# A change to a kernel

A Trainium2 kernel in Tile for eight cores. Each change is traced through the code before it is run; then its result is given, and at the end why.

## The inputs

From the reference program:

~~~python
D_MODEL = 1024
BATCH = 1
SEQ = 512
DEPTH = 2
N_MIXERS = 2
CHUNK = 128
GMLP_WIDTH = 2 * D_MODEL
GMLP_GROUPS = 8
GMLP_GROUP_DIM = GMLP_WIDTH // GMLP_GROUPS
FOX_HEAD_DIM = 64
FOX_HEADS = D_MODEL // FOX_HEAD_DIM
FOX_WIDTH = FOX_HEADS * FOX_HEAD_DIM
Q_BLOCK = 128
D_FF = 4 * D_MODEL
N_GMLP = (DEPTH + 1) // 2
N_FOX = DEPTH // 2
RMS_EPS = 1e-6
LN_EPS = 1e-5
kernel_name = "hybrid_gmlp_fox_sqrelu_trunk"
_drawn_inputs = setup_float32
def setup_float32(seed: int = 0) -> dict:
    key = jax.random.key(0)
    ks = jax.random.split(key, 20)
    f32 = jnp.float32
    D, E, G, W, H, Dh = D_MODEL, GMLP_WIDTH, GMLP_GROUPS, FOX_WIDTH, FOX_HEADS, FOX_HEAD_DIM
    nrm = lambda k, shape, s: jax.random.normal(k, shape, f32) * s
    x = nrm(ks[0], (BATCH, SEQ, D), 1.0)
    gmlp_w_in = nrm(ks[1], (N_GMLP, D, 2 * E), D ** -0.5)
    gmlp_ln_g = 1.0 + nrm(ks[2], (N_GMLP, E), 0.02)
    gmlp_ln_b = nrm(ks[3], (N_GMLP, E), 0.02)
    gmlp_w_s = nrm(ks[4], (N_GMLP, G, CHUNK, CHUNK), CHUNK ** -0.5)
    gmlp_b_s = 1.0 + nrm(ks[5], (N_GMLP, G, CHUNK), 0.1)
    gmlp_w_out = nrm(ks[6], (N_GMLP, E, D), E ** -0.5)
    fox_w_in = nrm(ks[7], (N_FOX, D, 4 * W + H), D ** -0.5)
    fox_b_f = jnp.linspace(0.0, 4.0, H, dtype=f32)[None, :] + nrm(ks[8], (N_FOX, H), 0.1)
    fox_q_g = 1.0 + nrm(ks[9], (N_FOX, Dh), 0.02)
    fox_k_g = 1.0 + nrm(ks[10], (N_FOX, Dh), 0.02)
    fox_w_out = nrm(ks[11], (N_FOX, W, D), W ** -0.5)
    mix_norm_g = 1.0 + nrm(ks[12], (DEPTH, D), 0.02)
    mlp_norm_g = 1.0 + nrm(ks[13], (DEPTH, D), 0.02)
    mlp_w1 = nrm(ks[14], (DEPTH, D, D_FF), D ** -0.5)
    mlp_w2 = nrm(ks[15], (DEPTH, D_FF, D), D_FF ** -0.5)
    return {"x": x, "gmlp_w_in": gmlp_w_in, "gmlp_ln_g": gmlp_ln_g, "gmlp_ln_b": gmlp_ln_b,
            "gmlp_w_s": gmlp_w_s, "gmlp_b_s": gmlp_b_s, "gmlp_w_out": gmlp_w_out,
            "fox_w_in": fox_w_in, "fox_b_f": fox_b_f, "fox_q_g": fox_q_g, "fox_k_g": fox_k_g,
            "fox_w_out": fox_w_out, "mix_norm_g": mix_norm_g, "mlp_norm_g": mlp_norm_g,
            "mlp_w1": mlp_w1, "mlp_w2": mlp_w2}
def setup_float32(seed=0):
    import zlib
    import numpy as np
    out = dict(_drawn_inputs(seed))
    spreads = {}
    factors = {'gmlp_ln_g': 6.803,
     'gmlp_ln_b': 7.147,
     'fox_q_g': 8.0,
     'fox_k_g': 8.0,
     'mix_norm_g': 3.215}
    for name, (base, spread) in spreads.items():
        noise = np.random.default_rng([zlib.crc32(name.encode()), seed]).standard_normal(out[name].shape)
        drawn = base * np.exp(spread * noise) if base else spread * noise
        out[name] = __import__('jax').numpy.asarray(drawn.astype(out[name].dtype))
    for name, factor in factors.items():
        out[name] = (out[name] * factor).astype(out[name].dtype)
    return out
def setup_inputs():
    return {k: jnp.asarray(v).astype(jnp.bfloat16) for k, v in setup_float32(0).items()}
~~~

## The kernel

This version passes the check below.

~~~python
from concourse import bass, mybir
BF = mybir.dt.bfloat16
F32 = mybir.dt.float32
ALU = mybir.AluOpType
ACTF = mybir.ActivationFunctionType
AX = mybir.AxisListType
GROUPS = [list(range(8))]
NCH = 4
I32 = mybir.dt.int32
ALL8 = ("core_a", "core_b", "hbm")
def input_shard_spec():
    return {
        "gmlp_ln_g": (None, ALL8),
        "gmlp_ln_b": (None, ALL8),
        "gmlp_w_s": (None, ALL8, None, None),
        "gmlp_b_s": (None, ALL8, None),
        "gmlp_w_out": (None, ALL8, None),
        "fox_b_f": (None, ALL8),
        "fox_w_out": (None, ALL8, None),
        "mlp_w1": (None, None, ALL8),
        "mlp_w2": (None, ALL8, None),
    }
ORDER = (
    "A.0.1 Aq.1.0 A.1.1 Aq.0.0 Ax.0.0 Ax.1.0 B.0.0 CSP.0.0 A.2.1 Aq.2.0 Lg.0.0 Aq.3.0 B.1.0 A.3.0 Ax.2.0 "
    "Ax.3.0 L1a.0.0 C1.0.0 B.2.0 C1b.0.0 L1b.0.0 CST.0.0 C1.1.0 C1b.1.0 B.3.0 KW.9.1 L2a.0.0 KW.5.1 "
    "TB.0.0 C2.0.0 L2b.0.0 C2.1.0 C3.0.0 C3.1.0 C1.2.0 C1b.2.0 C1.3.0 C4.0.2 C2.2.0 C1b.3.0 C4.1.2 C2.3.0 "
    "C3.2.0 C3.3.0 R0.0.0 C4.2.2 R0.1.1 C4.3.0 S0.0.1 R0.2.1 LFa.0.0 M1.0.0 M1.1.0 M2.0.2 S0.1.1 S0.2.1 "
    "LFb.0.0 R1.0.3 M1.2.0 FWa.0.1 M2.1.2 S1.0.2 LFo.0.0 R0.3.0 FWb.0.0 Fm.0.1 M2.2.2 R1.1.3 F1a.0.1 "
    "F1.0.0 F1b.0.1 Fb.0.0 Fv.0.1 S1.1.2 Fq.0.0 R1.2.3 Fm.1.1 M1.3.0 KW.0.0 F1.1.0 F1a.1.0 F1b.1.1 "
    "L3a.0.0 Fd.0.0 Fb.1.0 Fv.1.1 Fd.1.0 Fq.1.0 M2.3.2 S0.3.0 S1.2.1 KW.7.0 KW.3.0 F2.0.1 Fe.0.0 F2.1.1 "
    "Fe.1.0 L3b.0.0 F30.0.0 F31.0.0 F30.1.0 R1.3.1 Fm.2.1 F4.0.2 Fr0.0.0 Fr1.0.0 Fr0.1.0 F1a.2.0 Frr.0.0 "
    "F31.1.0 F5.0.0 S1.3.2 W3a.0.3 F1.2.0 KW.1.0 F1b.2.1 Fm.3.1 KW.2.0 L4a.0.0 Fb.2.0 Fq.2.0 F1.3.0 "
    "F1a.3.0 L4b.0.0 Fd.2.0 Fr1.1.0 F1b.3.1 Fv.2.1 Fv.3.1 F6.0.0 Fq.3.0 Fb.3.0 Fe.2.0 Frr.1.0 KW.6.0 "
    "F2.2.0 Fd.3.0 F7.0.2 F4.1.3 F2.3.1 F30.2.0 F31.2.0 Fr0.2.0 Fr1.2.0 Fe.3.0 Frr.2.0 F5.1.0 F30.3.0 "
    "F31.3.0 KW.4.0 F6.1.1 R2.0.0 Fr1.3.0 F4.2.3 F7.1.1 F5.2.0 Fr0.3.0 Frr.3.0 F4.3.3 F6.2.1 W3b.0.1 "
    "S2.0.0 F5.3.0 R2.1.2 F7.2.0 F6.3.1 Nq.0.1 N1.0.0 S2.1.2 R2.2.3 Nr.0.0 Nq.1.1 F7.3.2 KW.8.0 N1.1.0 "
    "N2.0.2 R2.3.3 S2.2.2 Nr.2.0 Nr.1.0 R3.0.2 Nq.2.1 N2.1.2 S2.3.2 N1.2.0 R3.1.2 N1.3.0 Nq.3.1 OUT.0.0 "
    "N2.2.1 N2a.3.1 OUT.1.0 Nr.3.0 N2b.3.1 R3.2.1 R3a.3.1 R3b.3.0 OUT.2.0 OUTa.3.0 OUTb.3.0 "
)
def kernel(tc, ins, outs):
    nc = tc.nc
    V, S, G, PE, SY = nc.vector, nc.scalar, nc.gpsimd, nc.tensor, nc.sync
    out = outs[0]
    with (
        tc.sbuf_pool(name="w", bufs=1) as wp,
        tc.sbuf_pool(name="rx", bufs=1) as rp,
        tc.sbuf_pool(name="act", bufs=2) as ap_,
        tc.psum_pool(name="pa", bufs=1) as pa,
        tc.psum_pool(name="pb", bufs=1) as pb,
        tc.manual_schedule(),
    ):
        uid = [0]
        ring = [0, 0]
        def one(shape, dt, name):
            return wp.tile(shape, dt, name=name)
        def psa(shape, dt=F32):
            uid[0] += 1
            ring[0] += 1
            return pa.tile(shape, dt, name=f"pa{uid[0]}", tag=f"a{ring[0] % 4}")
        def psb(shape, dt=F32):
            uid[0] += 1
            ring[1] += 1
            return pb.tile(shape, dt, name=f"pb{uid[0]}", tag=f"b{ring[1] % 4}")
        def tmp(shape, dt, tag, bufs=2):
            uid[0] += 1
            return ap_.tile(shape, dt, name=f"{tag}{uid[0]}", tag=tag, bufs=bufs)
        mm = PE.matmul
        SYNC = mybir.DependencyInfo(mybir.DependencyClass.Sync, mybir.DependencyReason.DATA)
        xt = [one([128, 1024], BF, f"xt{c}") for c in range(NCH)]
        rows = one([128, 128], BF, "rows")
        warm = one([128, 2], F32, "warm")
        onesm = one([128, 128], BF, "onesm")
        V.memset(warm[:], 0.0)
        V.memset(onesm[:], 1.0 / 1024)
        gin = one([128, 8, 512], BF, "gin")
        gin_src = ins["gmlp_w_in"][0].rearrange("(k p) f -> p k f", p=128)
        SY.dma_start(out=xt[0][:], in_=ins["x"][0, 0:128, :])
        SY.dma_start(out=rows[0:16, :], in_=ins["mix_norm_g"].rearrange("i (k p) -> (i k) p", p=128))
        S.activation(warm[:, 1:2], warm[:, 0:1], ACTF.Gelu_apprx_tanh)
        SY.dma_start(out=xt[1][:], in_=ins["x"][0, 128:256, :])
        sp_pid = SY.partition_id()
        ac_pid = S.partition_id()
        for k0, n, eng, pid in ((4, 4, S, ac_pid), (0, 4, SY, sp_pid)):
            ks = slice(k0, k0 + n)
            for j in range(2):
                eng.dma_start(out=gin[:, ks, 256 * j : 256 * j + 256], in_=gin_src[:, ks, bass.ds(pid * 256 + 2048 * j, 256)])
        SY.dma_start(out=xt[2][:], in_=ins["x"][0, 256:384, :])
        SY.dma_start(out=xt[3][:], in_=ins["x"][0, 384:512, :])
        ws_raw = one([128, 128], BF, "ws_raw")
        SY.dma_start(out=ws_raw[:], in_=ins["gmlp_w_s"][0, 0])
        lng = one([128, 256], BF, "lng")
        lnb = one([128, 256], BF, "lnb")
        SY.dma_start(out=lng[:], in_=ins["gmlp_ln_g"][0].partition_broadcast(128))
        SY.dma_start(out=lnb[:], in_=ins["gmlp_ln_b"][0].partition_broadcast(128))
        SY.dma_start(out=rows[34:35, :], in_=ins["gmlp_b_s"][0])
        SY.dma_start(out=rows[16:32, :], in_=ins["mlp_norm_g"].rearrange("i (k p) -> (i k) p", p=128))
        for r, g in ((32, "fox_q_g"), (33, "fox_k_g")):
            SY.dma_start(out=rows[r : r + 1, :].rearrange("o (h d) -> o h d", h=2), in_=ins[g][0:1, :].unsqueeze(1).to_broadcast([1, 2, 64]))
        gout = one([128, 2, 1024], BF, "gout")
        gout_src = ins["gmlp_w_out"][0].rearrange("(k p) f -> p k f", p=128)
        w1 = [one([128, 8, 512], BF, f"w1_{i}") for i in range(2)]
        w2 = [one([128, 4, 1024], BF, f"w2_{i}") for i in range(2)]
        fw = one([128, 8, 514], BF, "fw")
        fout = one([128, 1024], BF, "fout")
        bf_bc = one([128, 2], BF, "bf_bc")
        fsrc = ins["fox_w_in"][0].rearrange("(k p) f -> p k f", p=128)
        last = {}
        def act(*args, **kw):
            last["act"] = S.activation(*args, **kw)
            return last["act"]
        def ld(o, i):
            d = SY.dma_start(out=o, in_=i)
            if "act" in last:
                tc.add_manual_dep(d.ins, last["act"].ins.name, SYNC, reason="pace the weight loads")
        def load_gout(c):
            for q in range(2):
                ld(gout[:, q], gout_src[:, q])
        def load_w1(i, h):
            sa = ins["mlp_w1"][i].rearrange("(k p) f -> p k f", p=128)
            for q in (2 * h, 2 * h + 1):
                ld(w1[i][:, 2 * q : 2 * q + 2, :], sa[:, 2 * q : 2 * q + 2, :])
        def load_w2(i, h):
            sb = ins["mlp_w2"][i].rearrange("(k p) f -> p k f", p=128)
            for q in (2 * h, 2 * h + 1):
                ld(w2[i][:, q], sb[:, q])
        def load_fw(h):
            if h == 0:
                ld(fw[:, :, 256:258], fsrc[:, :, bass.ds(sp_pid * 2 + 4096, 2)])
            ks = slice(4 * h, 4 * h + 4)
            for j in range(4):
                ld(fw[:, ks, 128 * j + j // 2 * 2 : 128 * j + j // 2 * 2 + 128], fsrc[:, ks, bass.ds(sp_pid * 128 + 1024 * j, 128)])
        def load_fo(c):
            ld(bf_bc[:], ins["fox_b_f"][0].partition_broadcast(128))
            ld(fout[:], ins["fox_w_out"][0])
        loads = dict(
            Lg=load_gout,
            L1a=lambda c: load_w1(0, 0),
            L1b=lambda c: load_w1(0, 1),
            L2a=lambda c: load_w2(0, 0),
            L2b=lambda c: load_w2(0, 1),
            LFa=lambda c: load_fw(0),
            LFb=lambda c: load_fw(1),
            LFo=load_fo,
            L3a=lambda c: load_w1(1, 0),
            L3b=lambda c: load_w1(1, 1),
            L4a=lambda c: load_w2(1, 0),
            L4b=lambda c: load_w2(1, 1),
        )
        ident = one([128, 128], BF, "ident")
        identf = one([128, 128], F32, "identf")
        trif = one([128, 128], BF, "trif")
        cmask = one([128, 128], BF, "cmask")
        mhalf = one([128, 8], F32, "mhalf")
        wsm = one([128, 128], BF, "wsm")
        qT = [one([128, 128], BF, f"qT{c}") for c in range(NCH)]
        G.memset(ident[:], 0.0)
        G.affine_select(out=ident[:], in_=ident[:], pattern=[[-1, 128]], compare_op=ALU.not_equal, fill=1.0, base=0, channel_multiplier=1)
        V.memset(trif[:], -1.0)
        V.memset(cmask[:], 0.0)
        V.memset(mhalf[:], -0.5)
        eps = one([128, 1], F32, "eps")
        V.memset(eps[:], 1e-6)
        V.tensor_copy(identf[:], ident[:])
        G.affine_select(out=trif[:], in_=trif[:], pattern=[[1, 128]], compare_op=ALU.is_ge, fill=0.0, base=0, channel_multiplier=-1)
        G.affine_select(out=cmask[:], in_=cmask[:], pattern=[[-1, 128]], compare_op=ALU.is_ge, fill=-1e30, base=0, channel_multiplier=1)
        dv_pid = V.partition_id()
        def keep_warm(n):
            spin = psa([128, 128])
            for _ in range(n):
                PE.matmul(spin[:], onesm[:], onesm[:], start=True, stop=True)
        keep_warm(24)
        cols = one([128, 40], F32, "cols")
        gmix0 = cols[:, 0:8]
        gmix1 = cols[:, 8:16]
        gmlp0 = cols[:, 16:24]
        gmlp1 = cols[:, 24:32]
        qg, kg, bs = cols[:, 32:33], cols[:, 33:34], cols[:, 34:35]
        def bc(ap2, shape):
            return ap2.unsqueeze(2).to_broadcast(shape)
        def bcm(ap2, shape):
            return ap2.unsqueeze(1).to_broadcast(shape)
        rs = {}
        ag = {}
        for s in range(4):
            for c in range(NCH):
                if (s, c) != (3, NCH - 1):
                    rs[s, c] = rp.tile([128, 8, 128], BF, name=f"rs{s}_{c}")
                    ag[s, c] = rp.tile([128, 1024], BF, name=f"ag{s}_{c}")
        rsh = [rp.tile([128, 8, 64], BF, name=f"rsh{q}") for q in range(2)]
        agh = [rp.tile([128, 8, 64], BF, name=f"agh{q}") for q in range(2)]
        st = [rp.tile([128, 8, 6], F32, name=f"st{c}") for c in range(NCH)]
        mr = {(s, c): rp.tile([128, 128], F32, name=f"mr{s}_{c}") for s in (1, 2) for c in range(NCH)}
        souts = [t[:] for t in (*rs.values(), *ag.values(), *st, *mr.values(), *rsh, *agh)]
        nsem = 34 + 3 * NCH
        xo = [one([128, 8, 16], F32, f"xo{c}") for c in range(NCH)]
        z = [one([128, 512], BF, f"z{c}") for c in range(NCH)]
        vt = [one([128, 128], BF, f"vt{c}") for c in range(NCH)]
        kT = one([128, 512], BF, "kT")
        cbn = one([128, 2, 512], F32, "cbn")
        wsT = one([128, 128], BF, "wsT")
        with tc.collective(replica_groups=GROUPS, shared_outs=souts, sems=nsem) as cc:
            sems = iter(cc.sems)
            def bcast(dst, src, pat, kind):
                sem = next(sems)
                inc = cc.remote_dma_broadcast_einops(dst, src, remote_sem=sem, **{kind: pat})
                cc.wait_inc(sem, inc, acquire=[dst])
            live = {}
            def cp(eng, o, i, scale=None):
                if eng == "a":
                    act(o, i, ACTF.Copy, **({} if scale is None else {"scale": scale}))
                elif scale is None:
                    V.tensor_copy(o, i)
                else:
                    V.tensor_scalar(o, i, scale, None, ALU.mult)
            PAIR = ("av", "va", "aa", "vv")
            def A(c, v):
                if c == 0:
                    ct = psa([128, 16], BF)
                    PE.transpose(ct[:], rows[0:16, :], ident[0:16, 0:16])
                    V.tensor_copy(cols[:, 0:16], ct[:])
                xps = psa([128, 4, 128], BF), psb([128, 4, 128], BF)
                for k in range(8):
                    PE.transpose(xps[k // 4][:, k % 4, :], xt[c][:, 128 * k : 128 * k + 128], ident[:])
                hT = tmp([128, 8, 128], BF, "hT", 3)
                V.tensor_tensor(hT[:, 0:4], xps[0][:], bc(gmix0[:, 0:4], [128, 4, 128]), ALU.mult)
                if v:
                    V.tensor_tensor(hT[:, 4:8], xps[1][:], bc(gmix0[:, 4:8], [128, 4, 128]), ALU.mult)
                else:
                    for k in range(4):
                        act(hT[:, 4 + k], xps[1][:, k], ACTF.Copy, scale=gmix0[:, 4 + k : 5 + k])
                live["hT", c] = hT, xps
                if c == 0:
                    keep_warm(12)
            def Aq(c, v):
                sq = tmp([128, 8, 128], BF, "snd2", 2)
                rstd = tmp([128, 1], F32, "rstdx", 4)
                act(sq[:].rearrange("p a b -> p (a b)"), xt[c][:], ACTF.Square, scale=1.0 / 32, accum_out=rstd[:])
                V.tensor_scalar(rstd[:], rstd[:], 1e-6, None, ALU.add)
                G.tensor_tensor(rstd[:], rstd[:], mhalf[:, 0:1], ALU.pow)
                live["rstd", c] = rstd
            def Ax(c, v):
                for q in range(2):
                    V.tensor_copy(xo[c][:, 4 * q : 4 * q + 4], live["hT", c][1][q][:, :, bass.ds(dv_pid * 16, 16)])
            def B(c, v):
                hT, rstd = live["hT", c][0], live["rstd", c]
                uv = psa([128, 512])
                for k in (4, 5, 6, 7, 0, 1, 2, 3):
                    mm(uv[:], hT[:, k, :], gin[:, k, :], start=(k == 4), stop=(k == 3))
                act(z[c][:], uv[:], ACTF.Gelu_apprx_tanh, scale=rstd[:])
                bst = tmp([128, 6], F32, "bst", 4)
                V.bn_stats(bst[:], z[c][:, 256:512])
                bcast(st[c][:], bst[:], "R p f -> S p R f", "repeat")
            def CSP(c, v):
                G.affine_select(out=wsm[:], in_=ws_raw[:], pattern=[[-1, 128]], compare_op=ALU.is_ge, fill=0.0, base=0, channel_multiplier=1)
            def CST(c, v):
                ct3 = psa([128, 36], BF)
                PE.transpose(ct3[:, 0:35], rows[0:35, :], ident[0:35, 0:35])
                V.tensor_copy(cols[:, 16:35], ct3[:, 16:35])
                V.tensor_scalar(qg, qg, 0.125, None, ALU.mult)
                wps = psa([128, 128], BF)
                PE.transpose(wps[:], wsm[:], ident[:])
                V.tensor_copy(wsT[:], wps[:])
            def evac_a2a(s, c, pA, pB, v):
                snd = tmp([128, 8, 8, 16], BF, "snd", 3)
                sv = snd[:].rearrange("p s d t -> p d s t")
                cp(PAIR[v][0], sv[:, 0:4], pA[:].rearrange("p d (s t) -> p d s t", s=8))
                cp(PAIR[v][1], sv[:, 4:8], pB[:].rearrange("p d (s t) -> p d s t", s=8))
                bcast(rs[s, c][:], snd[:].rearrange("p s d t -> p s (d t)"), "R p S f -> S p R f", "rearrange")
            def tree(s, c):
                t1 = tmp([128, 4, 128], BF, "t1", 1)
                V.tensor_tensor(t1[:], rs[s, c][:, 0:4], rs[s, c][:, 4:8], ALU.add)
                t2 = tmp([128, 2, 128], BF, "t2", 1)
                V.tensor_tensor(t2[:], t1[:, 0:2], t1[:, 2:4], ALU.add)
                y = tmp([128, 128], F32, "yv")
                V.tensor_tensor(y[:], t2[:, 0], t2[:, 1], ALU.add)
                return y[:]
            def reduce_rs(s, c, v):
                if v:
                    return tree(s, c).rearrange("p (d t) -> p d t", d=8)
                yp = psa([128, 128])
                for r in range(8):
                    mm(yp[:], ident[:], rs[s, c][:, r, :], start=(r == 0), stop=(r == 7))
                return yp[:].rearrange("p (d t) -> p d t", d=8)
            def send_x(s, c, a, b, op=ALU.add):
                h = tmp([128, 16, 8], BF, "h", 4)
                V.tensor_tensor(h[:].rearrange("p t d -> p d t"), a, b, op)
                bcast(ag[s, c][:].rearrange("p (r f) -> p r f", r=8), h[:].rearrange("p t d -> p (t d)"), "R p f -> S p R f", "repeat")
                return h
            def send_ms(s, c, h, v):
                m = tmp([128, 16], F32, "msend", 4)
                if v == 2:
                    ss = psa([128, 16, 8])
                    mm(ss[:], onesm[:], h[:], start=True, stop=True)
                    V.tensor_reduce(m[:], ss[:], AX.X, ALU.add)
                else:
                    ss = psa([128, 16])
                    for k in range(8):
                        mm(ss[:], onesm[:], h[:, :, k], start=(k == 0), stop=(k == 7))
                    cp("av"[v], m[:], ss[:])
                bcast(mr[s, c][:].rearrange("p (r t) -> p r t", r=8), m[:], "R p f -> S p R f", "repeat")
            def mean_sq(s, c, v):
                if v:
                    dst = tmp([128, 1], F32, "mcv", 4)
                    diag = tmp([128, 128], BF, "diag", 1)
                    V.tensor_tensor_reduce(diag[:], mr[s, c][:], identf[:], 1.0, 0.0, ALU.mult, ALU.add, dst[:])
                else:
                    dst = psa([128, 1])
                    mm(dst[:], mr[s, c][0:1, :], identf[0:1, 0:1], start=True, stop=True)
                return dst
            def rhs(s, c, k):
                return ag[s, c][:].rearrange("p (n d) -> p d n", d=8)[:, k]
            def C1(c, v):
                mv = tmp([128, 2], F32, "mv", 4)
                V.bn_aggr(mv[:], st[c][:].rearrange("p r f -> p (r f)"))
                rv = tmp([128, 1], F32, "rv", 4)
                V.tensor_scalar(rv[:], mv[:, 1:2], 1e-5, None, ALU.add)
                G.tensor_tensor(rv[:], rv[:], mhalf[:, 0:1], ALU.pow)
                live["mv", c] = mv, rv
            def C1b(c, v):
                v1 = tmp([128, 256], F32, "v1", 3)
                V.scalar_tensor_tensor(v1[:], z[c][:, 256:512], live["mv", c][0][:, 0:1], lng[:], ALU.subtract, ALU.mult)
                live["v1", c] = v1
            def C2(c, v):
                v1, rv = live["v1", c], live["mv", c][1]
                vn = tmp([128, 256], BF, "vn", 3)
                V.scalar_tensor_tensor(vn[:], v1[:], rv[:], lnb[:], ALU.mult, ALU.add)
                sp = psa([128, 256])
                mm(sp[:], wsT[:], vn[:], start=True, stop=True)
                live["sp", c] = sp
            def C3(c, v):
                o = tmp([128, 256], BF, "o")
                V.scalar_tensor_tensor(o[:], live["sp", c][:], bs, z[c][:, 0:256], ALU.add, ALU.mult)
                ops = psa([128, 2, 128], BF)
                for j in range(2):
                    PE.transpose(ops[:, j, :], o[:, 128 * j : 128 * j + 128], ident[:])
                oT = tmp([128, 2, 128], BF, "oT", 3)
                cp("av"[v], oT[:], ops[:])
                live["oT", c] = oT
            def C4(c, v):
                oT = live["oT", c]
                pp = [psb([128, 4, 128]) for _ in range(2)]
                for d in range(8):
                    for k in range(2):
                        mm(pp[d // 4][:, d % 4, :], gout[:, k, 128 * d : 128 * d + 128], oT[:, k, :], start=(k == 0), stop=(k == 1))
                evac_a2a(0, c, *pp, v)
            def R0(c, v):
                y = reduce_rs(0, c, v)
                V.tensor_tensor(xo[c][:], xo[c][:], y, ALU.add)
                send_x(0, c, xo[c][:], bc(gmlp0, [128, 8, 16]), ALU.mult)
                sq = tmp([128, 8, 16], BF, "sqo", 4)
                act(sq[:], xo[c][:], ACTF.Square)
                live["sq", c] = sq
            def S0(c, v):
                r2 = tmp([128, 16], F32, "r2", 4)
                if v:
                    ss = psa([128, 8, 16])
                    mm(ss[:], onesm[:], live["sq", c][:], start=True, stop=True)
                    V.tensor_reduce(r2[:], ss[:].rearrange("p d t -> p t d"), AX.X, ALU.add)
                    V.tensor_scalar(r2[:], r2[:], 1e-6, None, ALU.add)
                else:
                    ss = psa([128, 16])
                    for k in range(8):
                        mm(ss[:], onesm[:], live["sq", c][:, k, :], start=(k == 0), stop=(k == 7))
                    V.tensor_scalar(r2[:], ss[:], 1e-6, None, ALU.add)
                V.reciprocal(r2[:], r2[:])
                live["r2", c] = r2
            def fold(w, g, q, v):
                for j, eng in enumerate(("vvva", "vvaa", "aaaa", "vvvv")[v]):
                    k = 4 * q + j
                    cp(eng, w[:, k], w[:, k], g[:, k : k + 1])
            def FWb(c, v):
                fold(fw, gmix1, 1, v)
            def m1(s, i, c):
                hp = psa([128, 4, 128])
                for f in range(4):
                    for k in range(8):
                        mm(hp[:, f, :], w1[i][:, k, 128 * f : 128 * f + 128], rhs(s, c, k), start=(k == 0), stop=(k == 7))
                r = tmp([128, 8, 64], BF, "relu", 2)
                act(r[:].rearrange("p a b -> p (a b)"), hp[:].rearrange("p a b -> p (a b)"), ACTF.Relu)
                a = tmp([128, 4, 128], BF, "sqr", 3)
                rv = r[:].rearrange("p a b -> p (a b)")
                V.tensor_tensor(a[:].rearrange("p a b -> p (a b)"), rv, rv, ALU.mult)
                live["a", s, c] = a
            def M1(c, v):
                m1(0, 0, c)
            def N1(c, v):
                m1(2, 1, c)
            def M2(c, v):
                a = live["a", 0, c]
                pp = [psb([128, 4, 128]) for _ in range(2)]
                for d in range(8):
                    for k in range(4):
                        mm(pp[d // 4][:, d % 4, :], w2[0][:, k, 128 * d : 128 * d + 128], a[:, k, :], start=(k == 0), stop=(k == 3))
                evac_a2a(1, c, *pp, v)
            def R1(c, v):
                y = reduce_rs(1, c, v // 2)
                y2 = tmp([128, 8, 16], F32, "y2", 3)
                V.tensor_tensor(y2[:], y, bcm(live["r2", c][:], [128, 8, 16]), ALU.mult)
                h = send_x(1, c, y2[:], xo[c][:])
                square(c, h, v % 2)
                V.tensor_tensor(xo[c][:], xo[c][:], y2[:], ALU.add)
            def square(c, h, v):
                sq = tmp([128, 16, 8], BF, "sqh", 4)
                if v:
                    V.tensor_tensor(sq[:], h[:], h[:], ALU.mult)
                else:
                    act(sq[:], h[:], ACTF.Square)
                live["sqh", c] = sq
            def S1(c, v):
                send_ms(1, c, live["sqh", c], v)
            def S2(c, v):
                send_ms(2, c, live["sqh", c], v)
            def F1(c, v):
                pq = psa([128, 258])
                for k in range(8):
                    mm(pq[:], rhs(1, c, k), fw[:, k, 0:258], start=(k == 0), stop=(k == 7))
                pv = psa([128, 256])
                for k in range(8):
                    mm(pv[:], rhs(1, c, k), fw[:, k, 258:514], start=(k == 0), stop=(k == 7))
                live["pj", c] = pq, pv
            def Fm(c, v):
                live["mc", c] = mean_sq(1, c, v)
            def F1a(c, v):
                mc = live["mc", c]
                rh = tmp([128, 1], F32, "rh", 4)
                eq = tmp([128, 1], F32, "eq", 4)
                if v != 1:
                    V.tensor_scalar(eq[:], mc[:], 1e-6, 1e-12, ALU.mult, ALU.add)
                if v:
                    act(rh[:], mc[:], ACTF.Ln, bias=eps[:])
                    act(rh[:], rh[:], ACTF.Exp, scale=-0.5)
                if v == 1:
                    V.tensor_scalar(eq[:], mc[:], 1e-6, 1e-12, ALU.mult, ALU.add)
                if not v:
                    V.tensor_scalar(rh[:], mc[:], 1e-6, None, ALU.add)
                    G.tensor_tensor(rh[:], rh[:], mhalf[:, 0:1], ALU.pow)
                live["rh", c] = rh, eq
            def F1b(c, v):
                pq = live["pj", c][0]
                rq = tmp([128, 4], F32, "rq", 4)
                for j in range(4):
                    sq = tmp([128, 64], F32, "sqq", 2)
                    act(sq[:], pq[:, 64 * j : 64 * j + 64], ACTF.Square, scale=0.125, accum_out=rq[:, j : j + 1])
                eq = live["rh", c][1]
                if v:
                    act(rq[:], rq[:], ACTF.Ln, bias=eq[:])
                    act(rq[:], rq[:], ACTF.Exp, scale=-0.5)
                else:
                    V.tensor_scalar(rq[:], rq[:], eq[:], None, ALU.add)
                    G.tensor_tensor(rq[:], rq[:], mhalf[:, 0:4], ALU.pow)
                live["rq", c] = rq
            def Fb(c, v):
                u = tmp([128, 2], F32, "u", 4)
                V.scalar_tensor_tensor(u[:], live["pj", c][0][:, 256:258], live["rh", c][0][:], bf_bc[:], ALU.mult, ALU.add)
                e = tmp([128, 2], F32, "e", 4)
                V.scalar_tensor_tensor(e[:], u[:], -1.0, u[:], ALU.mult, ALU.min)
                act(e[:], e[:], ACTF.Exp)
                sp = tmp([128, 2], F32, "sp", 4)
                act(sp[:], e[:], ACTF.Ln, bias=1.0)
                live["u", c] = u, sp
            def Fq(c, v):
                qn = tmp([128, 4, 64], F32, "qn", 2)
                V.tensor_tensor(qn[:], live["pj", c][0][:, 0:256].rearrange("p (j f) -> p j f", j=4), bc(live["rq", c][:], [128, 4, 64]), ALU.mult)
                live["qn", c] = qn
            def Fv(c, v):
                pv, rh = live["pj", c][1], live["rh", c][0][:]
                cp("av"[v], vt[c][:], pv[:, 0:128], rh)
                sg = tmp([128, 128], F32, "sg", 4)
                V.tensor_scalar(sg[:], pv[:, 128:256], rh, -34.0, ALU.mult, ALU.max)
                act(sg[:], sg[:], ACTF.Exp, scale=-1.0)
                live["sg", c] = sg
            def Fd(c, v):
                u, sp = live["u", c]
                hi = tmp([128, 2], BF, "lfhi", 4)
                V.scalar_tensor_tensor(hi[:], u[:], 0.0, sp[:], ALU.min, ALU.subtract)
                lf = tmp([128, 2], F32, "lf", 4)
                V.scalar_tensor_tensor(lf[:], u[:], 0.0, sp[:], ALU.min, ALU.subtract)
                lo = tmp([128, 2], BF, "lflo", 4)
                V.tensor_tensor(lo[:], lf[:], hi[:], ALU.subtract)
                live["lf", c] = hi, lo
            def F2(c, v):
                qn = live["qn", c]
                qkT = [psa([128, 128]) for _ in range(2)]
                for j in range(2):
                    PE.transpose(qkT[j][:], qn[:, 2 * j : 2 * j + 2, :].rearrange("p a b -> p (a b)"), identf[:])
                cp("va"[v], qT[c][:], qkT[0][:], qg)
                cp("av"[v], kT[:, 128 * c : 128 * c + 128], qkT[1][:], kg)
            def Fe(c, v):
                cb = psa([128, 2, 128])
                for h in range(2):
                    for j, lf in enumerate(live["lf", c]):
                        mm(cb[:, h, :], lf[:, h : h + 1].to_broadcast([128, 128]), trif[:], start=(j == 0), stop=(j == 1))
                dst = cbn[:, :, 128 * c : 128 * c + 128]
                if c == 0:
                    V.tensor_copy(dst, cb[:])
                else:
                    V.tensor_tensor(dst, cb[:], cbn[:, :, 128 * c - 1 : 128 * c].to_broadcast([128, 2, 128]), ALU.add)
            def F3(h, c):
                n = 128 * (c + 1)
                sc = psa([128, 512])
                hs = slice(64 * h, 64 * h + 64)
                mm(sc[:, 0:n], qT[c][hs, :], kT[hs, 0:n], start=True, stop=False)
                mm(sc[:, n - 128 : n], ident[:], cmask[:], start=False, stop=True)
                L = tmp([128, 512], F32, "L", 2)
                nm = tmp([128, 1], F32, "nm", 4)
                V.tensor_tensor_reduce(L[:, 0:n], sc[:, 0:n], cbn[:, h, 0:n], -1.0, 3e38, ALU.add, ALU.min, nm[:])
                P = tmp([128, 512], BF, "P", 4)
                rsum = tmp([128, 1], F32, "rsum", 8)
                act(P[:, 0:n], L[:, 0:n], ACTF.Exp, scale=-1.0, bias=nm[:], accum_out=rsum[:])
                live["P", h, c] = P, rsum
            def Fr(h, c, v):
                rsum = live["P", h, c][1]
                hs = slice(64 * h, 64 * h + 64)
                if ("sgr", c) not in live:
                    live["sgr", c] = tmp([128, 128], F32, "sgr", 4)
                act(live["sgr", c][:, hs], live["sg", c][:, hs], ACTF.Ln, scale=rsum[:], bias=rsum[:])
            def Frr(c, v):
                act(live["sgr", c][:], live["sgr", c][:], ACTF.Exp, scale=-1.0)
            def F4(c, v):
                pts = []
                for h in range(2):
                    pt = psa([128, 4, 128], BF)
                    P = live["P", h, c][0]
                    for j in range(c + 1):
                        PE.transpose(pt[:, j, :], P[:, 128 * j : 128 * j + 128], ident[:])
                    PT = tmp([128, 4, 128], BF, "PT", 4)
                    cp(PAIR[v][h], PT[:, 0 : c + 1, :], pt[:, 0 : c + 1, :])
                    pts.append(PT)
                live["PT", c] = pts
            def F5(c, v):
                ot = psa([128, 128])
                og = tmp([128, 128], BF, "og", 3)
                for h in range(2):
                    hs = slice(64 * h, 64 * h + 64)
                    for j in range(c + 1):
                        mm(ot[:, hs], live["PT", c][h][:, j, :], vt[j][:, hs], start=(j == 0), stop=(j == c))
                V.tensor_tensor(og[:], ot[:], live["sgr", c][:], ALU.mult)
                live["og", c] = og
            def F6(c, v):
                ogp = psa([128, 128], BF)
                PE.transpose(ogp[:], live["og", c][:], ident[:])
                ogT = tmp([128, 128], BF, "ogT", 3)
                cp("av"[v], ogT[:], ogp[:])
                live["ogT", c] = ogT
            def F7(c, v):
                pp = [psb([128, 4, 128]) for _ in range(2)]
                for d in range(8):
                    mm(pp[d // 4][:, d % 4, :], fout[:, 128 * d : 128 * d + 128], live["ogT", c][:], start=True, stop=True)
                evac_a2a(2, c, *pp, v)
            def R2(c, v):
                y = reduce_rs(2, c, v // 2)
                square(c, send_x(2, c, y, xo[c][:]), v % 2)
            def Nq(c, v):
                mc = mean_sq(2, c, v)
                r2 = tmp([128, 1], F32, "r2n", 4)
                V.tensor_scalar(r2[:], mc[:], 1e-6, None, ALU.add)
                V.reciprocal(r2[:], r2[:])
                live["r2n", c] = r2
            def Nr(c, v):
                src = ag[2, c][:].rearrange("p (n d) -> p d n", d=8)
                if c < NCH - 1:
                    res = tmp([128, 128], BF, "res", 3)
                    V.tensor_copy(res[:].unsqueeze(1), src[:, bass.ds(dv_pid, 1)])
                    live["res", c] = res
                else:
                    sel = tmp([128, 64], BF, "sel", 1)
                    V.tensor_copy(sel[:], ident[:, bass.ds((dv_pid % 2) * 64, 64)])
                    live["sel"] = sel
                    for q in range(2):
                        res = tmp([128, 128], BF, f"resh{q}", 1)
                        V.tensor_copy(res[:].unsqueeze(1), src[:, bass.ds(dv_pid // 2 + 4 * q, 1)])
                        live["resh", q] = res
            def N2(c, v):
                a, r2 = live["a", 2, c], live["r2n", c]
                snd = tmp([128, 8, 128], BF, "snd2", 2)
                pp = [psb([128, 4, 128]) for _ in range(2)]
                for q in range(2):
                    for k in range(4):
                        mm(pp[q][:], a[:, k, :], w2[1][:, k, 512 * q : 512 * q + 512], start=(k == 0), stop=(k == 3))
                for q in range(2):
                    cp(PAIR[v][q], snd[:, 4 * q : 4 * q + 4], pp[q][:], r2[:])
                bcast(rs[3, c][:], snd[:], "R p S f -> S p R f", "rearrange")
            def R3(c, v):
                yp = psa([128, 128])
                mm(yp[:], live["res", c][:], ident[:], start=True, stop=(v == 2))
                h = tmp([128, 128], BF, "hlast", 2)
                if v == 2:
                    V.tensor_tensor(h[:], tree(3, c), yp[:], ALU.add)
                else:
                    for r in range(8):
                        mm(yp[:], ident[:], rs[3, c][:, r, :], start=False, stop=(r == 7))
                    cp("av"[v], h[:], yp[:])
                bcast(ag[3, c][:].rearrange("p (r f) -> p r f", r=8), h[:], "R p f -> S p R f", "repeat")
            def N2h(q, c, v):
                a, r2 = live["a", 2, c], live["r2n", c]
                snd = tmp([128, 8, 64], BF, "relu", 2)
                pp = [psb([128, 4, 64]) for _ in range(2)]
                for b in range(2):
                    for k in range(4):
                        d0 = 512 * q + 256 * b
                        mm(pp[b][:], a[:, k, :], w2[1][:, k, d0 : d0 + 256], start=(k == 0), stop=(k == 3))
                for b in range(2):
                    cp(PAIR[v][b], snd[:, 4 * b : 4 * b + 4], pp[b][:], r2[:])
                bcast(rsh[q][:], snd[:], "R p S f -> S p R f", "rearrange")
            def R3h(q, c, v):
                yp = psa([128, 64])
                mm(yp[:], live["resh", q][:], live["sel"][:], start=True, stop=False)
                for r in range(8):
                    mm(yp[:], ident[:], rsh[q][:, r, :], start=False, stop=(r == 7))
                h = tmp([128, 64], BF, "hlasth", 2)
                cp("av"[v], h[:], yp[:])
                bcast(agh[q][:], h[:], "R p f -> S p R f", "repeat")
            def OUT(c, v):
                SY.dma_start(out=out[0, 128 * c : 128 * c + 128, :], in_=ag[3, c][:])
            def OUTh(q, c):
                SY.dma_start(out=out[0, 128 * c : 128 * c + 128, 512 * q : 512 * q + 512], in_=agh[q][:].rearrange("p r f -> p (r f)"))
            stages = dict(A=A, Aq=Aq, B=B, C1=C1, C2=C2, C3=C3, C4=C4, R0=R0, S0=S0, M1=M1, M2=M2, R1=R1)
            stages.update(F1=F1, F1a=F1a, F1b=F1b, S1=S1, S2=S2, Fb=Fb, Fq=Fq, Fv=Fv, Fd=Fd, Fm=Fm, Frr=Frr, CSP=CSP, Ax=Ax, C1b=C1b, Nr=Nr, CST=CST, F2=F2, Fe=Fe,  F4=F4, F5=F5, F6=F6, F7=F7)
            stages.update(R2=R2, Nq=Nq, N1=N1, N2=N2, R3=R3, OUT=OUT, FWb=FWb)
            stages["F30"] = lambda c, v: F3(0, c)
            stages["F31"] = lambda c, v: F3(1, c)
            stages["Fr0"] = lambda c, v: Fr(0, c, v)
            stages["Fr1"] = lambda c, v: Fr(1, c, v)
            stages["N2a"] = lambda c, v: N2h(0, c, v)
            stages["N2b"] = lambda c, v: N2h(1, c, v)
            stages["R3a"] = lambda c, v: R3h(0, c, v)
            stages["R3b"] = lambda c, v: R3h(1, c, v)
            stages["OUTa"] = lambda c, v: OUTh(0, c)
            stages["OUTb"] = lambda c, v: OUTh(1, c)
            stages["FWa"] = lambda c, v: fold(fw, gmix1, 0, v)
            stages["W3a"] = lambda c, v: fold(w1[1], gmlp1, 0, v)
            stages["W3b"] = lambda c, v: fold(w1[1], gmlp1, 1, v)
            stages["TB"] = lambda c, v: S.preload_act_table_set("natural_log_exp_and_others")
            stages.update({k: (lambda f: lambda c, v: f(c))(f) for k, f in loads.items()})
            stages["KW"] = lambda c, v: keep_warm((0, 8, 4)[v]) if v else None
            for item in ORDER.split():
                name, c, v = item.split(".")
                stages[name](int(c), int(v))
~~~

## The check

Each version is built for the chip and then run in the instruction-level simulator with its race detector on. The run must end, and the outputs must be finite and agree with the reference within bounds. A version can fail by a data race, a semaphore race, a deadlock, NaN or inf, wrong values, a read of memory that it has not written, or a refusal by the build. The simulator fills memory that was never written with NaN and refuses most reads of bytes that still belong to an earlier tile. Tile gives a tile its slot at its first write; tiles of one tag take their slots in the order in which the code first writes them, while other ready work may be reordered; a deadlock over slots is found when the kernel is built. The race detector takes semaphore waits and drains, with what follows from them, as order. Queue order serves between TensorE's matmuls and transposes, except in the row-tile case below; on another engine it does not order a compute instruction's write after an earlier compute instruction's read, whatever the distance. It also counts as data races, when nothing orders them, two engines on one PSUM bank and 32-partition quadrant, reads included; two matmuls from different row tiles of one tiling mode into one bank and quadrant; and two Pool instructions in which different Q7 cores both read or both write the same 16 partitions, the cores being counted from each operand's start partition. A wait on an engine's compute instruction covers its earlier compute instructions. Most reads of SBUF or PSUM bytes last written under another tensor's name are refused, padding included.

## Change 1, to the kernel above

~~~diff
--- before.py
+++ after.py
@@ -21,21 +21,21 @@
         "mlp_w2": (None, ALL8, None),
     }
 ORDER = (
-    "A.0.1 Aq.1.0 A.1.1 Aq.0.0 Ax.0.0 Ax.1.0 B.0.0 CSP.0.0 A.2.1 Aq.2.0 Lg.0.0 Aq.3.0 B.1.0 A.3.0 Ax.2.0 "
-    "Ax.3.0 L1a.0.0 C1.0.0 B.2.0 C1b.0.0 L1b.0.0 CST.0.0 C1.1.0 C1b.1.0 B.3.0 KW.9.1 L2a.0.0 KW.5.1 "
-    "TB.0.0 C2.0.0 L2b.0.0 C2.1.0 C3.0.0 C3.1.0 C1.2.0 C1b.2.0 C1.3.0 C4.0.2 C2.2.0 C1b.3.0 C4.1.2 C2.3.0 "
-    "C3.2.0 C3.3.0 R0.0.0 C4.2.2 R0.1.1 C4.3.0 S0.0.1 R0.2.1 LFa.0.0 M1.0.0 M1.1.0 M2.0.2 S0.1.1 S0.2.1 "
-    "LFb.0.0 R1.0.3 M1.2.0 FWa.0.1 M2.1.2 S1.0.2 LFo.0.0 R0.3.0 FWb.0.0 Fm.0.1 M2.2.2 R1.1.3 F1a.0.1 "
-    "F1.0.0 F1b.0.1 Fb.0.0 Fv.0.1 S1.1.2 Fq.0.0 R1.2.3 Fm.1.1 M1.3.0 KW.0.0 F1.1.0 F1a.1.0 F1b.1.1 "
-    "L3a.0.0 Fd.0.0 Fb.1.0 Fv.1.1 Fd.1.0 Fq.1.0 M2.3.2 S0.3.0 S1.2.1 KW.7.0 KW.3.0 F2.0.1 Fe.0.0 F2.1.1 "
-    "Fe.1.0 L3b.0.0 F30.0.0 F31.0.0 F30.1.0 R1.3.1 Fm.2.1 F4.0.2 Fr0.0.0 Fr1.0.0 Fr0.1.0 F1a.2.0 Frr.0.0 "
-    "F31.1.0 F5.0.0 S1.3.2 W3a.0.3 F1.2.0 KW.1.0 F1b.2.1 Fm.3.1 KW.2.0 L4a.0.0 Fb.2.0 Fq.2.0 F1.3.0 "
-    "F1a.3.0 L4b.0.0 Fd.2.0 Fr1.1.0 F1b.3.1 Fv.2.1 Fv.3.1 F6.0.0 Fq.3.0 Fb.3.0 Fe.2.0 Frr.1.0 KW.6.0 "
-    "F2.2.0 Fd.3.0 F7.0.2 F4.1.3 F2.3.1 F30.2.0 F31.2.0 Fr0.2.0 Fr1.2.0 Fe.3.0 Frr.2.0 F5.1.0 F30.3.0 "
-    "F31.3.0 KW.4.0 F6.1.1 R2.0.0 Fr1.3.0 F4.2.3 F7.1.1 F5.2.0 Fr0.3.0 Frr.3.0 F4.3.3 F6.2.1 W3b.0.1 "
-    "S2.0.0 F5.3.0 R2.1.2 F7.2.0 F6.3.1 Nq.0.1 N1.0.0 S2.1.2 R2.2.3 Nr.0.0 Nq.1.1 F7.3.2 KW.8.0 N1.1.0 "
-    "N2.0.2 R2.3.3 S2.2.2 Nr.2.0 Nr.1.0 R3.0.2 Nq.2.1 N2.1.2 S2.3.2 N1.2.0 R3.1.2 N1.3.0 Nq.3.1 OUT.0.0 "
-    "N2.2.1 N2a.3.1 OUT.1.0 Nr.3.0 N2b.3.1 R3.2.1 R3a.3.1 R3b.3.0 OUT.2.0 OUTa.3.0 OUTb.3.0 "
+    "A.0.1 Aq.0.0 A.1.0 Ax.0.0 Aq.1.0 B.0.0 Ax.1.0 A.2.1 Aq.2.0 B.1.0 KW.6.0 Lg.0.0 A.3.0 Ax.2.0 Aq.3.0 "
+    "C1.1.0 L1a.0.0 C1.0.0 B.2.0 Ax.3.0 C1b.0.0 CSP.0.0 L1b.0.0 C1b.1.0 B.3.0 CST.0.0 L2a.0.0 KW.0.1 "
+    "TB.0.0 KW.2.1 L2b.0.0 C2.0.0 C2.1.0 C3.0.0 KW.8.0 KW.5.1 C3.1.0 C1.2.0 C1b.2.0 C1.3.0 C4.0.2 C2.2.0 "
+    "C1b.3.0 C4.1.2 C2.3.0 C3.2.0 C3.3.1 R0.0.0 C4.2.2 R0.1.1 C4.3.1 S0.0.0 LFa.0.0 KW.1.0 R0.2.1 M1.0.0 "
+    "LFb.0.0 R0.3.1 S0.1.1 M1.1.0 FWa.0.1 M2.0.1 S0.3.1 S0.2.0 LFo.0.0 M1.2.0 M2.1.2 FWb.0.3 R1.0.3 "
+    "M2.2.2 S1.0.0 L3a.0.0 R1.1.2 Fm.0.1 R1.2.3 F1a.0.2 M1.3.0 S1.1.0 F1.0.0 F1b.0.1 S1.2.0 Fb.0.0 Fq.0.0 "
+    "Fv.0.1 Fm.1.1 Fm.2.1 L3b.0.0 F1a.1.0 W3a.0.3 L4a.0.0 F1.1.0 F1b.1.1 Fb.1.0 Fv.1.1 F1a.2.0 Fq.1.0 "
+    "F1.2.0 F1b.2.1 Fd.0.0 Fv.2.1 Fb.2.0 Fd.1.0 M2.3.2 Fq.2.0 Fd.2.0 Fe.0.0 F2.0.1 Fe.1.0 KW.3.0 L4b.0.0 "
+    "F2.1.1 Fe.2.0 F31.0.0 F30.0.0 F30.1.0 F2.2.0 KW.4.0 F31.1.0 R1.3.1 F4.0.2 Fr1.0.0 Fr0.0.0 F4.1.0 "
+    "Frr.0.0 Fr0.1.0 Fr1.1.0 F30.2.0 S1.3.1 F5.0.0 Frr.1.0 Fr0.2.0 F31.2.0 F5.1.0 F6.0.0 Fm.3.1 F1a.3.0 "
+    "W3b.0.3 F1.3.0 F1b.3.1 F6.1.0 Fb.3.0 F7.0.2 Fq.3.0 Fv.3.1 Fd.3.0 F2.3.0 Fr1.2.0 F7.1.0 Fe.3.0 KW.9.0 "
+    "F4.2.2 Frr.2.0 F30.3.0 F31.3.0 F5.2.0 Fr1.3.0 R2.0.1 F6.2.1 F4.3.1 R2.1.2 KW.7.0 Fr0.3.0 Frr.3.0 "
+    "F7.2.3 S2.0.0 F5.3.0 Nr.1.0 N1.0.0 Nr.0.0 F6.3.0 R2.2.2 S2.1.2 N1.1.0 Nq.0.1 Nq.1.1 F7.3.2 N2.0.1 "
+    "R2.3.3 N2.1.2 R3.0.2 Nr.2.0 S2.2.2 N1.2.0 Nq.2.1 S2.3.2 R3.1.2 OUT.0.0 N1.3.0 Nr.3.0 N2.2.2 Nq.3.1 "
+    "OUT.1.0 N2a.3.1 N2b.3.1 R3.2.1 R3a.3.1 R3b.3.0 OUT.2.0 OUTa.3.0 OUTb.3.0 "
 )
 def kernel(tc, ins, outs):
     nc = tc.nc
@@ -256,10 +256,10 @@
                 ct3 = psa([128, 36], BF)
                 PE.transpose(ct3[:, 0:35], rows[0:35, :], ident[0:35, 0:35])
                 V.tensor_copy(cols[:, 16:35], ct3[:, 16:35])
-                V.tensor_scalar(qg, qg, 0.125, None, ALU.mult)
                 wps = psa([128, 128], BF)
                 PE.transpose(wps[:], wsm[:], ident[:])
                 V.tensor_copy(wsT[:], wps[:])
+                V.tensor_scalar(qg, qg, 0.125, None, ALU.mult)
             def evac_a2a(s, c, pA, pB, v):
                 snd = tmp([128, 8, 8, 16], BF, "snd", 3)
                 sv = snd[:].rearrange("p s d t -> p d s t")
@@ -459,7 +459,7 @@
                 act(sp[:], e[:], ACTF.Ln, bias=1.0)
                 live["u", c] = u, sp
             def Fq(c, v):
-                qn = tmp([128, 4, 64], F32, "qn", 2)
+                qn = tmp([128, 4, 64], F32, "v1", 3)
                 V.tensor_tensor(qn[:], live["pj", c][0][:, 0:256].rearrange("p (j f) -> p j f", j=4), bc(live["rq", c][:], [128, 4, 64]), ALU.mult)
                 live["qn", c] = qn
             def Fv(c, v):
~~~

### Trace

1. Hunks in order.
   - ORDER string: re-sequences the stages and alters several variant digits. It touches the PSUM rings `a0..a3` and `b0..b3`, all `tmp` tags, the order of `next(sems)`, and the places of the paced loads among the stages.
   - `CST`: the `qg` scaling moves behind the `wsT` copy. It touches `cols[:, 32:33]`.
   - `Fq`: `qn` changes from tag "qn" with 2 slots to tag "v1" with 3 slots, shape [128,4,64] F32.

2. Completeness of the ORDER string. A stage missing would leave a `live` key unset or a buffer unwritten. Counting the new string: A, Aq, Ax, B, C1, C1b, C2, C3, C4, R0, S0, M1, M2, R1, S1, Fm, F1, F1a, F1b, Fb, Fq, Fv, Fd, F2, Fe, F30, F31, F4, Fr0, Fr1, Frr, F5, F6, F7, R2, S2, Nq, Nr and N1 occur once for each c of 0 to 3. N2, R3 and OUT occur for c of 0 to 2, with the a/b halves for 3. CSP, CST, TB, FWa, FWb, W3a, W3b and the twelve loads occur once each.
   Semaphores: 4 (st) + 15 (rs) + 15 (ag) + 8 (mr) + 2 + 2 = 46, and `nsem = 34 + 3 * NCH` is 46. Each is drawn once, by the same program on every core, so an altered draw order cannot mix increments.

3. PSUM ring a: does tile i get its first write before tile i-4 has had its last reader in code order? That could be a deadlock.
   - Start: warm 1; A.0 takes 2 (ct), 3 (xps) and 4 (warm); A.1 takes 5; Ax.0 reads 3; B.0 takes 6; Ax.1 reads 5.
   - A.2 takes 7, the slot of 3, already read. B.1 is 8. A.3 is 9, the slot of 5, read by Ax.1. Ax.2 reads 7. B.2 is 10. Ax.3 reads 9. B.3 is 11, the slot of 7, read. CST takes 12 and 13, and 13 follows 9. All hold.
   - KW.0.1 is 14, KW.2.1 is 15, C2.0 16, C2.1 17, C3.0 18, KW.5.1 19, C3.1 reads 17 and takes 20, whose predecessor 16 was read in C3.0. C2.2 21, C2.3 22, C3.2 23, C3.3 24.

4. Ring a, middle and end.
   - R0.0.0 25, S0.0 26, M1.0 27, S0.1 28, M1.1 29, S0.3 30, S0.2 31, M1.2 32, S1.0 33, M1.3 34, S1.1 35. Each is consumed inside its own stage.
   - F1.0 takes 36 and 37; S1.2 takes 38. F1b, Fb, Fq and Fv of chunk 0 have read both before F1.1 takes 39 and 40 (40 over 36).
   - F1.2 takes 41 (over 37, read in Fv.0) and 42. Fe.0 takes 43 over 39, after Fq.1. F2.0 takes 44 (over 40, read by Fv.1) and 45 (over 41, read by Fq.2). Fe.1 takes 46 over 42, read by Fv.2.
   - F1.3 takes 67 and 68, F6.1 69, F2.3 70 and 71. Tile 71 follows 67, whose last reader Fq.3 stands earlier; Fe.3's 72 follows 68, read by Fv.3.
   - The remaining tiles are consumed within a stage. Ring a closes. Ring b holds only the second halves of `xps`, all read by the four Ax stages before C4.0, and then pairs drained in place.

5. The tag change. Is any v1 slot still awaited when a `qn` takes it, and do three live `qn` fit? Writes under v1: C1b.0, C1b.1, C1b.2, C1b.3, Fq.0, Fq.1, Fq.2, Fq.3. C1b.3 follows C1b.0, read in C2.0, which stands earlier. Fq.0, Fq.1 and Fq.2 follow C1b.1, C1b.2 and C1b.3, read by C2.1, C2.2 and C2.3. All three stand before F2.0, which would have been one too many for two slots. Fq.3 follows Fq.0, read by F2.0's transposes, earlier in code. Both shapes are 256 F32 per partition, and `qn` is written in full, so no stale bytes are read. The old tag disappears, so space falls by 2 KiB.

6. Other rotating tags.
   - hT (3): A.3 reuses A.0's tile after B.0.
   - oT (3): C3.3 follows C3.0's tile, read by C4.0 earlier.
   - sqr (3): M1.3 after M2.0; N1.3 after N2.0.
   - P (4): first writes in order F31.0, F30.0, F30.1, F31.1, F30.2, F31.2, F30.3, F31.3. F30.2 and F31.2 follow F4.0; F30.3 and F31.3 follow F4.1.
   - PT (4): F4.2 after F5.0, F4.3 after F5.1. og and ogT (3): F5.3 after F6.0, F6.3 after F7.0. rsum has 8 slots for 8 uses. mcv (4) has its first four for Fm, and Nq comes after the F1a stages. res holds exactly three.

7. Producers before consumers.
   - Receives: C1.1 comes after B.1 and C1.0 after B.0; R0.c after C4.c; R1.c after M2.c; Fm.c after S1.c; R2.c after F7.c; Nq.c after S2.c; R3.c after N2.c. Sending always precedes waiting in the common program, so no cross-core cycle appears.
   - S0.3 ahead of S0.2 only needs R0.3, which stands earlier, and R1 reads `r2` by key.
   - Fe.2 reads column 255 of `cbn`, written in Fe.1; Fe.3 follows Fe.2. F30.2 follows F2.2 and Fe.2. F31.0 before F30.0 shares no state. Fr1.0 before Fr0.0 creates `sgr` through the `not in live` test, and Frr.0 follows both halves.
   - Folds: FWa follows LFa, FWb follows LFb, both precede F1.0. W3a and W3b follow L3a and L3b, once each, before N1.0.

8. Variant digits. A.1.0 sends four ScalarE Copies from the second `xps` bank while Ax.1 later has VectorE read it; these are accesses of one tile by two engines, which Tile orders per bank. `F1a.0.2` computes `eq` first, then Ln and Exp; both `rh` and `eq` are written. `F1a.1.0` and `F1a.2.0` use the Pool pow on SBUF tiles, legal since GpSimd stays off PSUM. `R2.0.1` reads a matmul-reduced tile through one VectorE operand only, so the PSUM input limit in the Trainium skill's PSUM page is met: `xo` is in SBUF. `FWb.0.3` and `R1.1.2` pick existing branches.

9. Activation tables: TB stands after B.3's gelu and no gelu follows, so later Ln and Exp are not mixed with a gelu need. For a function outside the active set the Trainium skill's ScalarE page notes that the back end places a load anyway.

10. The `qg` move in `CST`: the tensor_copy still writes `cols[:, 16:35]` first, the scaling follows on the same tile, and the first reader is F2.0. The `wsT` copy touches neither. CSP still precedes CST, and `ws_raw` is loaded in the preamble.

11. Paced loads: each `ld` waits on the last ScalarE activation already emitted, which depends only on earlier code, so no loop arises; the destinations of L3a, L3b, L4a and L4b are single-use tiles.

12. Weighing: every new order remains a topological one, both PSUM rings turn over in time, and all tags hold. The riskiest new access is `qn` in the v1 slots; `C2.3` before `Fq.2` and `F2.0` before `Fq.3` close it. The forecast is a pass, with residual doubt over a miscounted ring position.

Verdict before the run: it passes the check (chance of passing: 92 in 100).

### Result

The version passed the check.

## Why change 1 passed

A near version deadlocked:

~~~text
concourse.bass_interp.DeadlockException: Deadlock detected!
Tile pa214_1320 (needed by I-1322, InstMatmult from kernel.py::485) is waiting for a slot of tag 'a1' of pool 'pa' (bufs=1); all of that tag's slots are held by pa188_1214.
Tile qn208_1305 (needed by I-1306, InstTensorTensor from kernel.py::463) is waiting for a slot of tag 'qn' of pool 'act' (bufs=2); all of that tag's slots are held by qn166_1142, qn187_1212.
If the tiles on a line above must be live at the same time, raise bufs= for their tag or give some of them another tag.
[cut]
~~~

From that version to this one:

~~~diff
--- before.py
+++ after.py
@@ -460,5 +460,5 @@
                 live["u", c] = u, sp
             def Fq(c, v):
-                qn = tmp([128, 4, 64], F32, "qn", 2)
+                qn = tmp([128, 4, 64], F32, "v1", 3)
                 V.tensor_tensor(qn[:], live["pj", c][0][:, 0:256].rearrange("p (j f) -> p j f", j=4), bc(live["rq", c][:], [128, 4, 64]), ALU.mult)
                 live["qn", c] = qn
~~~

The weakest place is `Fq`: in the new ORDER, Fq.0, Fq.1 and Fq.2 all stand before F2.0, the first reader of a `qn`. Three `qn` tiles must live at once here, because F2.0's second transpose needs the slot of the `pq` of F1.2, whose last reader is Fq.2, and `qn = tmp([128, 4, 64], F32, "v1", 3)` supplies three slots. Their earlier tiles, C1b.1 to C1b.3, were read by C2.1 to C2.3. Fq.3 takes Fq.0's slot, which the F2.0 transposes have read.

The near version has the same ORDER with tag "qn" and 2 slots. Counting `uid` from the names, qn166 and qn187 are Fq.0 and Fq.1, qn208 is Fq.2, pa188 is the `pq` of F1.2, and pa214 is the second `qkT` of F2.0. The cycle closes on slots, their readers and the order that `tc.manual_schedule()` fixes on each engine: I-1306 (Fq.2) waits for a `qn` slot; the oldest, qn166, is released only after F2.0's second transpose, I-1322; that needs slot a1, held by pa188; and pa188's last reader is Fq.2; qn187 stays held too, since its readers, the transposes of F2.1, stand behind I-1322 on TensorE.

The rule is in the message and the check: a tile gets its slot at first write, once the previous holder's readers are done. The kernel before the change kept two slots safely because its ORDER put F2.0 before Fq.2. The deadlock came at build, so nothing reached a chip.

The trace in hindsight. Step 5 decided it: it found that all three writes precede F2.0, "one too many for two slots", and named the three C2 readers that free the v1 slots. Step 4 had already given the other half, tile 45 over 41, read by Fq.2, which is the a1 wait of the message. Recounted, the ring positions, the 46 semaphores and the 2 KiB agree with the code. The pass settles the closing doubt over a miscounted ring position for this build. No step rested on left-out lines.

To carry over. When a stage order is re-sequenced, count for each rotating tag how many tiles are written before the last reader of the oldest one, and check whether that reader's own PSUM slot depends on the write that is waiting.
